# A change to a kernel

A Trainium2 kernel in raw Bass. Each change is traced through the code before it is run; then its result is given, and at the end why.

## The inputs

From the reference program:

~~~python
D_MODEL = 1024
BATCH = 1
SEQ = 256
DEPTH = 1
PLE_DIM = 256
GMLP_WIDTH = 1024
GMLP_GROUPS = 8
GMLP_CHUNK = 128
MOBA_HEADS = 8
MOBA_HEAD_DIM = 128
MOBA_WIDTH = MOBA_HEADS * MOBA_HEAD_DIM
MOBA_BLOCK = 256
MOBA_TOPK = 3
MOBA_QCHUNK = 32
REL_BUCKETS = 32
REL_MAX_DISTANCE = 1024
PEER_HEADS = 8
PEER_N_KEYS = 128
PEER_N_EXPERTS = PEER_N_KEYS * PEER_N_KEYS
PEER_TOPK = 16
PEER_KEY_DIM = 256
PEER_KEY_HALF = PEER_KEY_DIM // 2
PEER_TOK_CHUNK = 128
IN_WIDTHS = (GMLP_WIDTH, GMLP_WIDTH, MOBA_WIDTH, MOBA_WIDTH, MOBA_WIDTH, D_MODEL, D_MODEL)
IN_TOTAL = sum(IN_WIDTHS)
LN_EPS = 1e-5
NEG_INF = -1e30
_first_inputs = first_inputs
_narrow_inputs = first_inputs
DEPTH_2 = 2
N_MIXERS = 3
HEAD_DIM = 64
N_HEADS = D_MODEL // HEAD_DIM
D_FF = 4 * D_MODEL
ROPE_THETA = 10000.0
NORM_EPS = 1e-6
NEG_INF_2 = -1e30
NSA_KV_GROUPS = 4
NSA_CMP_LEN = 32
NSA_CMP_STRIDE = 16
NSA_CMP_HIDDEN = 4 * HEAD_DIM
NSA_SEL_LEN = 64
NSA_TOP_N = 16
NSA_WINDOW = 512
NSA_SEL_QBLOCK = 32
def setup_inputs(seed=0):
    out = dict(first_inputs(seed))
    for name, value in second_inputs(seed + 1).items():
        if name != "x":
            out[name + "_2"] = value
    for name, value in third_inputs(seed + 2).items():
        if name != "x":
            out[name + "_3"] = value
    return out
def setup_inputs(seed=0):
    import zlib
    import numpy as np
    out = dict(_drawn_inputs(seed))
    spreads = {}
    factors = {'norm_g_2': 8.0,
     'nsa_cmp_pos_2': 6.475,
     'fox_b_f_2': 3.433,
     'c_3': 3.462,
     'ada_w_3': 3.309,
     'ada_b_3': 8.0,
     'norm1_w_3': 8.0,
     'norm2_w_3': 8.0,
     'final_norm_w_3': 7.536,
     'm_w_in_3': 7.485,
     'm_i_bias_3': 24.396,
     'm_f_bias_3': 8.0,
     'm_conv_w_3': 8.0,
     'm_conv_b_3': 64.0,
     'm_norm_w_3': 8.0,
     'm_w_out_3': 7.55,
     'h_w_in_3': 6.355,
     'h_norm_w_3': 64.0,
     'h_w_out_3': 6.298,
     'ffn_w_gate_3': 6.019,
     'ffn_w_up_3': 5.619,
     'ffn_w_down_3': 5.657,
     'moe_router_3': 8.0,
     'moe_w_gate_3': 8.0,
     'moe_w_up_3': 7.524,
     'moe_w_down_3': 7.494}
    for name, (base, spread) in spreads.items():
        noise = np.random.default_rng([zlib.crc32(name.encode()), seed]).standard_normal(out[name].shape)
        drawn = base * np.exp(spread * noise) if base else spread * noise
        out[name] = jnp.asarray(drawn.astype(out[name].dtype))
    for name, factor in factors.items():
        out[name] = (out[name] * factor).astype(out[name].dtype)
    return out
~~~

## The kernel

This version passes the check below. Parts that the changes do not touch are left out, as marked.

~~~python
import math
from contextlib import ExitStack, contextmanager
import concourse.bass as bass
import numpy as np
from concourse import mybir
F32 = mybir.dt.float32
F32R = mybir.dt.float32r
BF16 = mybir.dt.bfloat16
U32 = mybir.dt.uint32
ALU = mybir.AluOpType
ACT = mybir.ActivationFunctionType
AX = mybir.AxisListType
P = 128
TOKENS = 256
TT = TOKENS // P
D = 1024
DK = D // P
CHUNK = 4096
RING = 4
WIDE = 512
NEG = -1e30
ALPHA = 2.0 ** 0.25
LN_EPS = 1e-5
RMS_EPS = 1e-6
# ... lines 25 to 31 left out
SLOTS = EXPERTS + EXTRA
# ... lines 33 to 144 left out
    bias = np.concatenate([toeplitz[:, :P, :P], toeplitz[:, P:, :]], 2).transpose(1, 0, 2).reshape(P, -1)
# ... lines 146 to 191 left out
    def __init__(self, eng, sem):
        self.eng, self.sem, self.n = eng, sem, 0
# ... lines 194 to 242 left out
    def wait(self, eng, c, turn=None):
# ... lines 244 to 250 left out
class Parts:
    SLOTS = 4
    def __init__(self, stream, kinds, hi, lo, high_ready, split, block_used):
        self.stream, self.hi, self.lo = stream, hi, lo
        self.high_ready, self.split, self.block_used = high_ready, split, block_used
        self.blocks = [(stream.taken + n, kind, q) for n, kind in enumerate(kinds) if kind != "." for q in range(4)]
        self.n_high = self.n_low = self.n_used = 0
# ... lines 258 to 283 left out
        c, _, q = self.blocks[b]
# ... lines 285 to 298 left out
def build(nc, d, widths, offsets):
    ctx = ExitStack()
    with ctx:
# ... lines 302 to 305 left out
        def sbuf(name, shape, dt=F32, mem=ctx):
            return mem.enter_context(buffer(name, shape, dt))
# ... lines 308 to 319 left out
        hT = sbuf("hT", [P, DK, TOKENS])
        n_cols = max(o + n for o, n in offsets["cols"].values())
        cols = sbuf("cols", [P, n_cols])
        ident = sbuf("ident", [P, P])
# ... lines 324 to 330 stand in the diff
        loaded = [ctx.enter_context(nc.semaphore(f"chunk_loaded_{i}")) for i in range(RING)]
        quarter_loaded = [ctx.enter_context(nc.semaphore(f"quarter_loaded_{i}")) for i in range(3)]
        used = ctx.enter_context(nc.semaphore("chunk_used"))
        row_used = ctx.enter_context(nc.semaphore("row_used"))
# ... lines 335 to 338 left out
        def col(name, n=0, rows=P):
            o = offsets["cols"][name][0] + n
            return cols[0:rows, o:o + 1]
# ... lines 342 to 345 left out
        def product_t(pe, rhs, blocks, at, ready, freed, banks=4):
# ... lines 347 to 360 left out
        def product_n(pe, lhsT, at, ready, freed, tiles=TT, k_tiles=DK):
# ... lines 362 to 375 left out
        PARTS = ("high_ready", "split", "block_used")
# ... lines 377 to 386 left out
        def parts_t(pe, weights, x_parts, at, ready, freed, x_ready=None):
# ... lines 388 to 404 left out
        def parts_n(pe, weights, x_parts, at, ready, freed, x_ready=None):
# ... lines 406 to 424 left out
        def bank_n(at, n=WIDE):
            return ps[:, 4 + 2 * (at % 2):6 + 2 * (at % 2), 0:n]
        ALL_T = [(n * P, P) for n in range(4)]
        def keep_warm(pe, n, bank):
            columns = ones[:].bitcast(BF16)
            for _ in range(n):
                pe.matmul(ps[:, bank, :], columns[:, 0:P], columns, start=True, stop=True, skip_group_check=True)
        def transposes(pe, src, ready, freed, blocks=DK, banks=4, first=0):
            for b in range(blocks):
# ... lines 434 to 437 left out
                last.then_inc(ready, 1)
        stats = sbuf("stats", [P, TT, 2, 6])
# ... lines 440 to 450 stand in the diff
        def halves(ap):
            return ap.rearrange("p (c n) -> p c n", c=2)
# ... lines 453 to 485 stand in the diff
# ... lines 486 to 497 left out
            dve.wait_ge(rstd_ready, 1)
            for t in range(TT):
                last = dve.scalar_tensor_tensor(out[:, t, :], y[:, t, :], rstd[:, t:t + 1], b, ALU.mult, ALU.add)
# ... lines 501 to 536 stand in the diff
                    else:
                        dve.wait_ge(self.act_hi, b // 2 + 1)
                        dve.tensor_tensor(self.parts[1][:, b, :], hT[:, b, :], self.parts[0][:, b, :],
                                          ALU.subtract).then_inc(self.ready, 1)
        with signals("x_loaded", "pool_step") as (x_loaded, pool_step), nc.Block() as block:
# ... lines 542 to 549 left out
            def _(pool):
# ... lines 551 to 556 stand in the diff
                pool.affine_select(out=ident[:], in_=ident[:], compare_op=ALU.not_equal, fill=1.0, base=0,
# ... lines 558 to 567 left out
        def mixers(mem):
# ... lines 569 to 581 left out
                def _(sp):
                    sp.dma_start(buf[:], d["mix"]).then_inc(params_loaded, 16)
                    stream.feed(sp, 10)
                    sp.dma_start(x[:], d["x"]).then_inc(x_loaded, 16)
                    sp.wait_ge(x_loaded, 16)
# ... lines 587 to 643 left out
                def _(sp):
                    sp.dma_start(buf_rel[:], d["rel"]).then_inc(rel_loaded, 16)
                    sp.wait_ge(rel_loaded, 16)
# ... lines 647 to 666 left out
                def _(pool):
                    for g in range(8):
                        pool.wait_ge(mixed_read, g + 1)
                        pool.tensor_tensor(uT[:, g, :], uT[:, g, :], gate[:, g % 2, :], ALU.mult).then_inc(gated, 1)
# ... lines 671 to 689 left out
            with signals("g_ready", "g_read", "t_ready", "t_read", "summed", "part_hi", "part_ready", "u_ready", *PARTS,
# ... lines 691 to 696 left out
                def _(sp):
                    stream.feed(sp, 8)
# ... lines 699 to 744 left out
                def _(pool):
                    for b in range(DK):
                        pool.wait_ge(t_read, DK + b + 1)
# ... lines 748 to 756 stand in the diff
                block = own.enter_context(nc.Block())
                @block.sync
                def _(sp):
                    sp.dma_start(buf_ln[:], d["ln1"]).then_inc(params_loaded, 16)
                    stream.feed(sp, 2)
# ... lines 762 to 771 left out
                def _(dve):
                    step = Chain(dve, dve_step)
                    weights.low(dve, 8)
                    for at in range(2):
                        dve.wait_ge(n_ready, at + 1)
                        for t in range(TT):
# ... lines 778 to 780 left out
                            if at == 1:
                                step(last)
                                dve.tensor_scalar(less_mean[:, t:t + 1], row_sum[:, t, 0:1], row_sum[:, t, 1:2], -1.0 / D,
                                                  ALU.add, ALU.mult).then_inc(mean_ready, 1)
# ... lines 785 to 798 stand in the diff
                act.wait_ge(turned, b + 1)
                act.activation(out[:, b, :], ps[:, b % 4, 0:TOKENS], ACT.Copy).then_inc(turned_read, 1)
        class HeadsT:
            SIGNALS = ("o_high_ready", "o_ready")
            def __init__(self, parts):
                self.parts = parts
            def begin(self, sems, mem):
                self.high_ready, self.ready = sems
            def turn(self, pe):
                pe.wait_ge(self.ready, 4)
            def high(self, act):
                for b in range(4):
                    act.activation(self.parts[0][:, 2 * b:2 * b + 2, :], ps[:, 4 + b, :].rearrange("p (k n) -> p k n", k=2),
                                   ACT.Copy).then_inc(self.high_ready, 1)
            def low(self, dve):
                for b in range(4):
                    dve.wait_ge(self.high_ready, b + 1)
                    o = slice(2 * b, 2 * b + 2)
                    dve.tensor_tensor(self.parts[1][:, o, :], ps[:, 4 + b, :].rearrange("p (k n) -> p k n", k=2),
                                      self.parts[0][:, o, :], ALU.subtract).then_inc(self.ready, 2)
            def operands(self, dve, weights):
# ... lines 820 to 827 stand in the diff
                    scored, scores_read, biased, exped, probs_ready, probs_turned, turned_copied, weighted, dve_step), \
                    ExitStack() as mem:
# ... lines 830 to 899 left out
        def feed_forward(kind, tiles, act_func, x_parts, gates=1, starts=True, stops=True, scale_by=None, work=None,
# ... lines 901 to 912 left out
            with signals("up_ready", "acted", "scaled_ready", "full_ready", "high_ready", "hidden_ready", "down_done",
# ... lines 914 to 1022 left out
                def _(act):
# ... lines 1024 to 1044 left out
                            split_down(j + 1, i)
# ... lines 1046 to 1056 stand in the diff
                        dve.wait_ge(up_hi_ready, later(j + 1, i))
                        dve.tensor_tensor(up_lo[:, j % 2, :], raw(j)[:, 0:n_up], up_hi[:, j % 2, :], ALU.subtract).then_inc(up_split, 1)
# ... lines 1059 to 1116 left out
                        step(j)
# ... lines 1118 to 1127 stand in the diff
            x_parts = token_parts(mem)
# ... lines 1129 to 1161 left out
                    def _(sp):
                        sp.dma_start(buf[:], d["peer"]).then_inc(params_loaded, 16)
                        stream.feed(sp, 7)
# ... lines 1165 to 1233 left out
                    def _(act):
                        for n in range(TT * groups // 4):
                            act.wait_ge(scored, n + 1)
                            act.activation(score[:, n // 4, n % 4 * 4:n % 4 * 4 + 4, :],
                                           ps[:, n % 4, :].rearrange("p (b n) -> p b n", b=4), ACT.Copy).then_inc(score_read, 1)
                    @block.gpsimd
                    def _(pool):
                        pool.iota(key_no[:], pattern=[[1, KEYS]], base=0, channel_multiplier=0,
                                  allow_small_or_imprecise_dtypes=True)
# ... lines 1243 to 1258 left out
                    def _(sp):
                        stream.feed(sp, len(SEARCH_CHUNKS))
                    @block.gpsimd
                    def _(pool):
                        pool.memset(cond_at[:], 0.0).then_inc(zeroed, 1)
                        pool.memset(one_at[:, 0:BAND - 1], 0.0)
                        pool.memset(one_at[:, BAND - 1:BAND], 1.0)
                        pool.memset(one_at[:, BAND:], 0.0)
# ... lines 1267 to 1343 left out
            with ExitStack() as dense:
# ... lines 1345 to 1353 left out
# ... lines 1354 to 1361 stand in the diff
                def _(sp):
                    for g in range(ADA_ROWS // BIAS_ROWS):
                        sp.dma_start(mod[g * BAND + ADA_ROWS:(g + 1) * BAND, :],
                                     d["ada"][g * BIAS_ROWS:(g + 1) * BIAS_ROWS, :]).then_inc(bias_loaded, 16)
                    sp.wait_ge(bias_loaded, 16 * (ADA_ROWS // BIAS_ROWS))
                @block.tensor
                def _(pe):
                    keep_warm(pe, 40, 0)
                @block.vector
                def _(dve):
                    step = Chain(dve, dve_step)
                    for t in range(TT):
# ... lines 1374 to 1388 stand in the diff
# ... lines 1389 to 1414 left out
                def _(sp):
                    stream.feed(sp, len(SPREAD_CHUNKS))
# ... lines 1417 to 1507 left out
        def early_down(acted_of, gates, work):
            full = work[:, 1]
            first = stream.taken
            with signals("full_ready", "high_ready", "hidden_ready", "down_done", "down_hi_ready", "down_split") as (
# ... lines 1512 to 1518 left out
                def _(sp):
                    stream.feed(sp, EARLY // 4)
# ... lines 1521 to 1561 left out
                def _(pe):
# ... lines 1563 to 1585 left out
# ... lines 1586 to 1598 stand in the diff
                if beside is not None:
                    beside.begin(sems[len(PARTS):])
# ... lines 1601 to 1603 left out
                    def _(sp):
                        stream.feed(sp, 2)
# ... lines 1606 to 1620 left out
                def _(act):
# ... lines 1622 to 1644 stand in the diff
                        mixer.operands(dve, weights)
                        dve.wait_ge(n_ready, 1)
# ... lines 1647 to 1673 stand in the diff
            x_parts = token_parts(mem)
            with ExitStack() as mix:
# ... lines 1676 to 1688 left out
                with signals("params_loaded", "t_ready", "t_read", "n_ready", "n_read", "pool_step", "rot_made", "rotated", "with_sin",
# ... lines 1690 to 1695 left out
                    norm = PreNorm(lambda b: col("norm_g", b), x_parts, sems[len(PARTS):], own)
                    block = own.enter_context(nc.Block())
                    @block.sync
                    def _(sp):
                        sp.dma_start(buf[:], d["nsa"]).then_inc(params_loaded, 16)
                        stream.feed(sp, 6)
                        sp.wait_ge(params_loaded, 16)
                    @block.tensor
                    def _(pe):
# ... lines 1705 to 1737 left out
# ... lines 1738 to 1745 stand in the diff
# ... lines 1746 to 1755 left out
                    def _(dve):
# ... lines 1757 to 1783 left out
# ... lines 1784 to 1790 stand in the diff
# ... lines 1791 to 1827 left out
                    def _(sp):
                        stream.feed(sp, 2)
# ... lines 1830 to 1968 left out
                attention(16, scores, logits, lambda i, g, s: v_tok[:, s, of(i)[2], 2 * of(i)[0] + g, :], out,
# ... lines 1970 to 1976 stand in the diff
            x_parts = token_parts(mem)
            with ExitStack() as mix:
# ... lines 1979 to 1986 left out
                with signals("params_loaded", "t_ready", "t_read", "n_ready", "n_read", "act_step", "dve_step", "summed",
# ... lines 1988 to 1991 left out
                    norm = PreNorm(lambda b: col("norm_g", 2 * DK + b), x_parts, sems[len(PARTS):], own, xhat=v)
# ... lines 1993 to 2002 left out
                    def _(pe):
# ... lines 2004 to 2025 left out
# ... lines 2026 to 2033 stand in the diff
                                act.activation(forget[:, 0], ps[0:HEADS_B, 0, 0:TOKENS], ACT.Identity,
                                               bias=col("b_f", rows=HEADS_B)).then_inc(t_read, 1)
# ... lines 2036 to 2052 left out
                    def _(dve):
# ... lines 2054 to 2073 left out
                        for n in range(2):
                            dve.wait_ge(n_ready, n + 1)
# ... lines 2076 to 2082 stand in the diff
                        pool.affine_select(out=pick[:], in_=pick[:], compare_op=ALU.not_equal, fill=-1.0, base=0,
# ... lines 2084 to 2100 left out
                          lambda i, a: i % 2 == 0)
# ... lines 2102 to 2113 stand in the diff
                    gated_y = mixer.squares
# ... lines 2115 to 2121 left out
                    def _(pe):
                        beside.select(pe)
                if mixer is not None:
                    @block.sync
                    def _(sp):
                        stream.feed(sp, 2)
# ... lines 2128 to 2135 left out
                def _(act):
                    if mixer is not None:
# ... lines 2138 to 2142 left out
                        for c in range(2):
# ... lines 2144 to 2155 stand in the diff
                        mixer.operands(dve, weights)
# ... lines 2157 to 2174 left out
                    def _(sp):
                        sp.dma_start(*ahead).then_inc(ahead_loaded, 16)
                        sp.wait_ge(ahead_loaded, 16)
        class GateRows:
            SIGNALS = ("repeated", "repeated_read")
            def __init__(self, layer, gates):
                self.rows = [layer * 12 + piece * 2 + half for piece in (2, 5) for half in range(2)]
                self.gates = [gate[:, half * WIDE:half * WIDE + WIDE] for gate in gates for half in range(2)]
# ... lines 2183 to 2196 left out
            def __init__(self, shifts, gates, gain):
                super().__init__(0, gates)
                self.shifts, self.gain = shifts, gain
# ... lines 2200 to 2226 left out
            def __init__(self, o, gate, first_w, parts):
                self.o, self.gate, self.first_w, self.parts = o, gate, first_w, parts
# ... lines 2229 to 2280 left out
        def mlstm(mem, x_parts, normalise):
# ... lines 2282 to 2290 left out
            with ExitStack() as conv, signals(
# ... lines 2292 to 2317 left out
                def _(sp):
                    stream.feed(sp, 7)
                @block.tensor
                def _(pe):
# ... lines 2322 to 2363 left out
                    for p in range(n_pairs):
# ... lines 2365 to 2369 left out
                        for h in (2 * p, 2 * p + 1):
                            pe.wait_ge(near_ready, h + 1)
                            pe.wait_ge(far_ready, h + 1)
                            for b in range(3):
                                last = pe.transpose(ps[:, 2 + h % 2, b * P:b * P + P], probs[h][:, b * P:b * P + P], ident[:])
                            last.then_inc(probs_turned, 1)
# ... lines 2376 to 2383 stand in the diff
                        if at in (4, 5):
                            act.activation(gate_t[:, at - 4], ps[lanes, at % 4, 0:TOKENS], ACT.Identity,
                                           bias=col("i_bias" if at == 4 else "f_bias", rows=HEADS_C)).then_inc(t_read, 1)
# ... lines 2387 to 2500 left out
                            dve.tensor_scalar(o, o, total[:, h, 0:1], None, ALU.mult).then_inc(near_ready, 1)
# ... lines 2502 to 2508 stand in the diff
            return HeadNorm(v, out_gate, 0, x_parts)
        def hgrn2(mem, normalise):
# ... lines 2511 to 2538 left out
            with own, signals("t_ready", "t_read", "n_ready", "n_read", "g_copied", "act_step", "dve_step", "diff_ready", "exped",
# ... lines 2540 to 2548 left out
                def _(sp):
                    stream.feed(sp, 8)
                @block.tensor
                def _(pe):
                    norm.turn(pe)
                    at = 0
                    for _ in range(4):
                        at = parts_t(pe, weights, x_parts, at, t_ready, t_read, norm.ready if at == 0 else None)
                    for n in range(4):
# ... lines 2558 to 2565 stand in the diff
# ... lines 2566 to 2588 left out
                def _(dve):
# ... lines 2590 to 2624 left out
# ... lines 2625 to 2631 stand in the diff
# ... lines 2632 to 2748 left out
        def mixture(normalise, scratch):
            with signals("logits_ready", "nat_ready", "nat_high", "nat_split", "shares_ready", "exped", "assigned_ready", "ranked",
# ... lines 2751 to 3068 left out
                def _(act):
# ... lines 3070 to 3116 left out
                    for g in range(tiles):
# ... lines 3118 to 3132 left out
                        if g + 1 < tiles:
# ... lines 3134 to 3139 stand in the diff
                    step = Chain(pool, pool_step)
                    pool.iota(number[:], pattern=[[1, EXPERTS]], base=0, channel_multiplier=0, allow_small_or_imprecise_dtypes=True)
                    pool.iota(position, pattern=[[1, P]], base=1, channel_multiplier=0, allow_small_or_imprecise_dtypes=True)
# ... lines 3143 to 3149 stand in the diff
                fox(own, buf_end)
# ... lines 3151 to 3172 left out
# ... lines 3173 to 3188 stand in the diff
                def _(sp):
                    for t in range(TT):
                        sp.wait_ge(normed, t + 1)
                        sp.dma_start(d["out"][:, t, :], x[:, t, :]).then_inc(stored, 16)
                    sp.wait_ge(stored, 16 * TT)
# ... lines 3194 to 3204 left out
    for section, parts in _param_layout(a).items():
# ... lines 3206 to 3224 left out
~~~

## The check

Each version is built for the chip and then run in the instruction-level simulator with its race detector on. The run must end, and the outputs must be finite and agree with the reference within bounds. A version can fail by a data race, a semaphore race, a deadlock, NaN or inf, wrong values, a read of memory that it has not written, or a refusal by the build. The simulator fills memory that was never written with NaN and refuses most reads of bytes that still belong to an earlier tile.

## Change 1, to the kernel above

~~~diff
--- before.py
+++ after.py
@@ -324,7 +324,8 @@
         ones = sbuf("ones", [P, TOKENS])
         mask = sbuf("mask", [P, TRI])
         eps_ln = sbuf("eps_ln", [P, 1])
-        minus_half = sbuf("minus_half", [P, 16])
+        eps_rms = sbuf("eps_rms", [P, 1])
+        minus_half = sbuf("minus_half", [P, TT])
         mod = sbuf("mod", [P, WIDE])
         band_row = sbuf("band_row", [P, BAND])
         ps = ctx.enter_context(nc.psum_tensor("ps", [P, 8, WIDE], F32))
@@ -440,11 +441,11 @@
         moments = sbuf("moments", [P, TT, 2])
         squares = sbuf("squares", [P, TT, 2])
         x_squares = sbuf("x_squares", [P, TT, 2])
-        x_square_parts = [1]
         row_sum = sbuf("row_sum", [P, TT, 2])
         less_mean = sbuf("less_mean", [P, TT])
         root_of_one = sbuf("root_of_one", [P, 1])
         spare = sbuf("spare", [P, TT])
+        x_root, y_root, first_half = moments[:, :, 0], moments[:, :, 1], spare
         rstd = sbuf("rstd", [P, TT])
         def y_banks(t):
             return ps[:, 4 + 2 * t:6 + 2 * t, :]
@@ -453,33 +454,33 @@
         def power(pool, var_ready, rstd_ready):
             pool.wait_ge(var_ready, 1)
             pool.tensor_tensor(rstd[:], spare[:], minus_half[:, 0:TT], ALU.pow).then_inc(rstd_ready, 1)
-        def token_powers(pool, var_ready, rstd_ready):
-            for t in range(TT):
-                pool.wait_ge(var_ready, t + 1)
-                pool.tensor_tensor(rstd[:, t:t + 1], spare[:, t:t + 1], minus_half[:, 0:1], ALU.pow).then_inc(rstd_ready, 1)
+        def warm_root(act):
+            act.activation(root_of_one[:], ones[:, 0:1], ACT.Sqrt)
+        def invert(dve, root, rooted, t, inverted):
+            dve.wait_ge(rooted, t + 1)
+            dve.reciprocal(rstd[:, t:t + 1], root[:, t:t + 1]).then_inc(inverted, 1)
+            dve.wait_ge(inverted, t + 1)
         def mean_square(act, out, of, to):
             return act.activation(out, of, ACT.Square, scale=D ** -0.5, accum_out=to)
-        def variance(dve, sums, t, parts):
-            if parts == 2:
-                return dve.tensor_scalar(spare[:, t:t + 1], sums[:, t, 0:1], sums[:, t, 1:2], RMS_EPS, ALU.add, ALU.add)
-            return dve.tensor_scalar(spare[:, t:t + 1], sums[:, t, 0:1], RMS_EPS, None, ALU.add)
-        def square_x(act, x_ready, junk, t):
+        def square_x(act, x_ready, junk, t, x_squared):
             act.wait_ge(x_ready, t + 1)
-            mean_square(act, junk[:, t, :], x[:, t, :], x_squares[:, t, 0:1])
-        def center(act, mean_ready, junk, squared):
+            mean_square(act, junk[:, t, :], x[:, t, :], x_squares[:, t, 0:1]).then_inc(x_squared, 1)
+            act.wait_ge(x_squared, t + 1)
+            act.activation(x_root[:, t:t + 1], x_squares[:, t, 0:1], ACT.Sqrt, bias=eps_rms[:])
+        def center(act, mean_ready, junk, squared, rooted):
             for t in range(TT):
                 act.wait_ge(mean_ready, t + 1)
                 act.activation(junk(t), halves(x[:, t, :]), ACT.Square, bias=less_mean[:, t:t + 1],
                                accum_out=squares[:, t, 0:1]).then_inc(squared, 1)
-        def norm_rows(dve, z, g, b, mean_ready, squared, var_ready, rstd_ready, weighed, normed):
+                act.wait_ge(squared, t + 1)
+                act.activation(y_root[:, t:t + 1], squares[:, t, 0:1], ACT.Sqrt, scale=1.0 / D, bias=eps_ln[:]).then_inc(rooted, 1)
+        def norm_rows(dve, z, g, b, mean_ready, rooted, inverted, weighed, normed):
             for t in range(TT):
                 dve.wait_ge(mean_ready, t + 1)
                 dve.scalar_tensor_tensor(z[:, t, :], x[:, t, :], less_mean[:, t:t + 1], g, ALU.add, ALU.mult).then_inc(weighed, 1)
-                dve.wait_ge(squared, t + 1)
-                dve.tensor_scalar(spare[:, t:t + 1], squares[:, t, 0:1], 1.0 / D, LN_EPS, ALU.mult, ALU.add).then_inc(var_ready, 1)
             for t in range(TT):
+                invert(dve, y_root, rooted, t, inverted)
                 dve.wait_ge(weighed, t + 1)
-                dve.wait_ge(rstd_ready, t + 1)
                 dve.scalar_tensor_tensor(x[:, t, :], z[:, t, :], rstd[:, t:t + 1], b, ALU.mult, ALU.add).then_inc(normed, 1)
         def layer_norm(dve, step, y, g, b, out, var_ready, rstd_ready, between=lambda n: None):
             for t in range(TT):
@@ -501,36 +502,43 @@
                 between(2 + t)
             return last
         class PreNorm:
-            SIGNALS = ("x_var_ready", "x_rstd_ready", "x_scaled", "x_turned", "x_turned_read", "x_act_hi",
-                       "x_part_hi", "x_part_ready")
-            def __init__(self, gain, x_parts, sems, mem, bias=None, xhat=None):
-                self.gain, self.bias, self.parts = gain, bias, x_parts
-                (self.var_ready, self.rstd_ready, self.scaled, self.turned, self.turned_read, self.act_hi,
-                 self.part_hi, self.ready) = sems
+            SIGNALS = ("x_inverted", "x_scaled", "x_turned", "x_turned_read", "x_act_hi", "x_part_hi", "x_part_ready")
+            def __init__(self, gain, x_parts, sems, mem, bias=None, xhat=None, whole=True):
+                self.gain, self.parts, self.whole = gain, x_parts, whole
+                self.bias = (lambda b: 0.0) if bias is None else bias
+                self.inverted, self.scaled, self.turned, self.turned_read, self.act_hi, self.part_hi, self.ready = sems
                 self.xhat = sbuf("xhat", [P, TT, D], mem=mem) if xhat is None else xhat
+            def turned_block(self, b):
+                return ps[:, b, 0:TOKENS]
             def scale(self, dve):
+                dve.reciprocal(rstd[:], x_root[:]).then_inc(self.inverted, 1)
+                dve.wait_ge(self.inverted, 1)
                 for t in range(TT):
-                    variance(dve, x_squares, t, x_square_parts[0]).then_inc(self.var_ready, 1)
+                    dve.tensor_scalar(self.xhat[:, t, :], x[:, t, :], rstd[:, t:t + 1], None, ALU.mult).then_inc(self.scaled, 1)
+            def turn(self, pe):
+                keep_warm(pe, 7, 0)
                 for t in range(TT):
-                    dve.wait_ge(self.rstd_ready, t + 1)
-                    dve.tensor_scalar(self.xhat[:, t, :], x[:, t, :], rstd[:, t:t + 1], None, ALU.mult).then_inc(self.scaled, 1)
-            def power(self, pool):
-                token_powers(pool, self.var_ready, self.rstd_ready)
-            def turn(self, pe):
-                keep_warm(pe, 11, 0)
-                pe.wait_ge(self.scaled, TT)
-                transposes(pe, self.xhat, self.turned, self.turned_read, first=4)
+                    pe.wait_ge(self.scaled, t + 1)
+                    for b in range(DK):
+                        last = pe.transpose(self.turned_block(b)[:, t * P:t * P + P], self.xhat[:, t, b * P:b * P + P], ident[:])
+                        if t == TT - 1:
+                            last.then_inc(self.turned, 1)
             def columns(self, act):
                 for b in range(DK):
                     act.wait_ge(self.turned, b + 1)
-                    bias = 0.0 if self.bias is None else self.bias(b)
-                    if b % 2 == 0 and self.parts is not None:
-                        act.activation(self.parts[0][:, b, :], ps[:, 4 + b % 4, 0:TOKENS], ACT.Identity, scale=self.gain(b),
-                                       bias=bias).then_inc(self.act_hi, 1)
-                    act.activation(hT[:, b, :], ps[:, 4 + b % 4, 0:TOKENS], ACT.Identity, scale=self.gain(b),
-                                   bias=bias).then_inc(self.turned_read, 1)
+                    if self.parts is not None and (not self.whole or b % 2 == 0):
+                        act.activation(self.parts[0][:, b, :], self.turned_block(b), ACT.Identity, scale=self.gain(b),
+                                       bias=self.bias(b)).then_inc(self.act_hi, 1)
+                    if self.whole:
+                        act.activation(hT[:, b, :], self.turned_block(b), ACT.Identity, scale=self.gain(b),
+                                       bias=self.bias(b)).then_inc(self.turned_read, 1)
             def split(self, dve):
                 for b in range(DK):
+                    if not self.whole:
+                        dve.wait_ge(self.act_hi, b + 1)
+                        dve.scalar_tensor_tensor(self.parts[1][:, b, :], self.turned_block(b), self.gain(b), self.parts[0][:, b, :],
+                                                 ALU.mult, ALU.subtract).then_inc(self.ready, 1)
+                        continue
                     dve.wait_ge(self.turned_read, b + 1)
                     if b % 2:
                         split_block(dve, hT, self.parts, b, self.part_hi, self.ready, b // 2)
@@ -551,6 +559,8 @@
                 step = Chain(pool, pool_step)
                 pool.memset(ones[:], 1.0)
                 pool.memset(minus_half[:], -0.5)
+                pool.memset(eps_ln[:], LN_EPS)
+                pool.memset(eps_rms[:], RMS_EPS)
                 pool.memset(mask[:], 0.0)
                 pool.memset(band_row[:], 0.0)
                 step(pool.memset(ident[:], 0.0))
@@ -748,9 +758,9 @@
                         pool.tensor_tensor(mT[:, b, :], mT[:, b, :], part_b[:, b, :], ALU.add).then_inc(summed, 1)
             projections.close()
             buf_ln, p = params("ln1", mem)
-            with signals("params_loaded", "n_ready", "n_read", "mean_ready", "squared", "var_ready", "rstd_ready", "dve_step",
+            with signals("params_loaded", "n_ready", "n_read", "mean_ready", "squared", "rooted", "inverted", "dve_step",
                          "weighed", "normed", "turned", "turned_read", *PARTS) as (
-                    params_loaded, n_ready, n_read, mean_ready, squared, var_ready, rstd_ready, dve_step,
+                    params_loaded, n_ready, n_read, mean_ready, squared, rooted, inverted, dve_step,
                     weighed, normed, turned, turned_read, *sems), ExitStack() as own:
                 weights = weight_parts("nn", sems, own)
                 z = hT[:].rearrange("p k n -> p (k n)").rearrange("p (t n) -> p t n", t=TT)
@@ -785,14 +795,13 @@
                             elif t == TT - 1:
                                 last.then_inc(n_read, 1)
                     dve.wait_ge(params_loaded, 16)
-                    norm_rows(dve, z, p["g"], p["b"], mean_ready, squared, var_ready, rstd_ready, weighed, normed)
-                @block.gpsimd
-                def _(pool):
-                    token_powers(pool, var_ready, rstd_ready)
+                    norm_rows(dve, z, p["g"], p["b"], mean_ready, rooted, inverted, weighed, normed)
                 @block.scalar
                 def _(act):
+                    weights.high(act, 4)
+                    warm_root(act)
                     weights.high(act, 8)
-                    center(act, mean_ready, lambda t: ps[:, 2 * t:2 * t + 2, :], squared)
+                    center(act, mean_ready, lambda t: ps[:, 2 * t:2 * t + 2, :], squared, rooted)
                     copy_turned(act, hT, turned, turned_read)
         def copy_turned(act, out, turned, turned_read):
             for b in range(DK):
@@ -820,8 +829,6 @@
                 weights.low(dve, 1)
                 self.low(dve)
                 weights.low(dve, 8)
-            def power(self, pool):
-                pass
         def attention(n, scores, logits, values, out, fresh, gate=None):
             with signals("scored", "scores_read", "biased", "exped", "probs_ready", "probs_turned", "turned_copied", "weighted",
                          "dve_step") as (
@@ -1046,11 +1053,13 @@
                     split_up(0)
                     if norm is not None:
                         norm.columns(act)
+                        act.activation(root_of_one[:], ones[:, 0:1], act_func)
                     split_up(1)
                     split_down(0)
                     run(act, step, tiles - 2)
                     for j in range(tiles - 2, tiles):
                         step(j)
+                    warm_root(act)
                 @block.vector
                 def _(dve):
                     def split_up(j, i=None):
@@ -1118,10 +1127,6 @@
                     if rows is not None:
                         dve.wait_ge(rows_summed, (len(LATE_ROWS) + 3) // 4)
                         dve.tensor_tensor(mod[:], mod[:], ps[:, 2, :], ALU.add)
-                if norm is not None:
-                    @block.gpsimd
-                    def _(pool):
-                        norm.power(pool)
         def peer(mem):
             expert = sbuf("expert", [P, 3, TOKENS], mem=mem)
             key_no = sbuf("key_no", [P, KEYS], mem=mem)
@@ -1354,8 +1359,8 @@
                 row_sums = sbuf("row_sums", [P, 4, WIDE], mem=dense)
                 feed_forward("peer", KEYS - EARLY, ACT.Gelu, x_parts, scale_by=gates, starts=False, work=work, ahead=(buf_2[:], d["ln2"]),
                              rows=(lambda k: cond_at[:, k, BAND - 1:BAND], one_at, row_sums))
-            with signals("bias_loaded", "mean_ready", "squared", "var_ready", "rstd_ready", "weighed", "normed", "dve_step") as (
-                    bias_loaded, mean_ready, squared, var_ready, rstd_ready, weighed, normed, dve_step), \
+            with signals("bias_loaded", "mean_ready", "squared", "rooted", "inverted", "weighed", "normed", "x_squared", "dve_step") as (
+                    bias_loaded, mean_ready, squared, rooted, inverted, weighed, normed, x_squared, dve_step), \
                     buffer("junk", [P, TT, D]) as junk, nc.Block() as block:
                 z = hT[:].rearrange("p k n -> p (k n)").rearrange("p (t n) -> p t n", t=TT)
                 @block.sync
@@ -1374,15 +1379,12 @@
                         o = halves(x[:, t, :])
                         step(dve.scalar_tensor_tensor(o, o, 1.0, y_banks(t), ALU.mult, ALU.add, accum_out=row_sum[:, t, 0:1]))
                         dve.tensor_scalar(less_mean[:, t:t + 1], row_sum[:, t, 0:1], -1.0 / D, None, ALU.mult).then_inc(mean_ready, 1)
-                    norm_rows(dve, z, p["g"], p["b"], mean_ready, squared, var_ready, rstd_ready, weighed, normed)
+                    norm_rows(dve, z, p["g"], p["b"], mean_ready, rooted, inverted, weighed, normed)
                 @block.scalar
                 def _(act):
-                    center(act, mean_ready, lambda t: halves(junk[:, t, :]), squared)
+                    center(act, mean_ready, lambda t: halves(junk[:, t, :]), squared, rooted)
                     for t in range(TT):
-                        square_x(act, normed, junk, t)
-                @block.gpsimd
-                def _(pool):
-                    token_powers(pool, var_ready, rstd_ready)
+                        square_x(act, normed, junk, t, x_squared)
         def load_gates(act, gates, slot, group):
             src = kept_gates.rearrange("b p (g n) -> b p g n", n=GROUP * SPAN)
             src = src[:, :, group, :] if type(group) is int else src[:, :, bass.ds(group, 1), :].rearrange("b p a n -> b p (a n)")
@@ -1586,13 +1588,12 @@
                     stream.taken += EARLY // 4
                     stream.pending = False
         def post_norm(g, mixer=None, beside=None):
-            with signals("n_ready", "n_read", "squared", "var_ready", "rstd_ready", "y_weighed", "x_ready", *PARTS,
+            with signals("n_ready", "n_read", "squared", "rooted", "inverted", "y_weighed", "x_ready", "x_squared", *PARTS,
                          *(mixer.SIGNALS if mixer else ()), *(beside.SIGNALS if beside else ())) as (
-                    n_ready, n_read, squared, var_ready, rstd_ready, y_weighed, x_ready, *sems), ExitStack() as own:
-                square_parts, first_weighed = (1, 0) if mixer is None else (2, 1)
+                    n_ready, n_read, squared, rooted, inverted, y_weighed, x_ready, x_squared, *sems), ExitStack() as own:
+                first_weighed = 0 if mixer is None else 1
                 weighed_y = sbuf("weighed_y", [P, TT, D], mem=own)
                 junk = sbuf("junk", [P, TT, D], mem=own)
-                x_square_parts[0] = 1
                 if mixer is not None:
                     weights = weight_parts("nn", sems[:len(PARTS)], own)
                     mixer.begin(sems[len(PARTS):], own)
@@ -1622,23 +1623,31 @@
                     if mixer is not None:
                         weights.high(act, 2)
                         mixer.high(act)
+                        weights.high(act, 4)
+                        warm_root(act)
                         weights.high(act, 8)
                         act.wait_ge(y_weighed, 1)
                         for t in range(TT):
-                            mean_square(act, junk[:, t, 0:WIDE], bank_n(0)[:, t, :], squares[:, t, 0:1])
+                            mean_square(act, junk[:, t, 0:WIDE], bank_n(0)[:, t, :], squares[:, t, 0:1]).then_inc(squared, 1)
+                        act.wait_ge(squared, TT)
+                        act.activation(first_half[:], squares[:, :, 0], ACT.Identity, bias=eps_rms[:]).then_inc(squared, 1)
                         act.wait_ge(n_ready, 2)
                     for t in range(TT):
                         if t == 1:
                             act.wait_ge(y_weighed, first_weighed + 1)
                         if mixer is not None:
-                            last = mean_square(act, junk[:, t, WIDE:], bank_n(1)[:, t, :], squares[:, t, 1:2])
+                            mean_square(act, junk[:, t, WIDE:], bank_n(1)[:, t, :], squares[:, t, 1:2]).then_inc(squared, 1)
+                            act.wait_ge(squared, TT + 2 + t)
+                            last = act.activation(y_root[:, t:t + 1], squares[:, t, 1:2], ACT.Sqrt, bias=first_half[:, t:t + 1])
                         else:
-                            last = mean_square(act, halves(junk[:, t, :]), y_banks(t), squares[:, t, 0:1])
-                        last.then_inc(squared, 1)
+                            mean_square(act, halves(junk[:, t, :]), y_banks(t), squares[:, t, 0:1]).then_inc(squared, 1)
+                            act.wait_ge(squared, t + 1)
+                            last = act.activation(y_root[:, t:t + 1], squares[:, t, 0:1], ACT.Sqrt, bias=eps_rms[:])
+                        last.then_inc(rooted, 1)
                     for t in range(TT):
                         if beside is not None:
                             beside.keep(act, t)
-                        square_x(act, x_ready, junk, t)
+                        square_x(act, x_ready, junk, t, x_squared)
                 @block.vector
                 def _(dve):
                     if mixer is not None:
@@ -1647,27 +1656,19 @@
                         dve.tensor_tensor(weighed_y[:, :, 0:WIDE], bank_n(0), spread(g[:, 0:WIDE], 1, TT), ALU.mult).then_inc(y_weighed, 1)
                         dve.wait_ge(n_ready, 2)
                     for t in (1, 0):
-                        if t == 0:
-                            dve.wait_ge(squared, 1)
-                            variance(dve, squares, 0, square_parts).then_inc(var_ready, 1)
                         if mixer is not None:
                             last = dve.tensor_tensor(weighed_y[:, t, WIDE:], bank_n(1)[:, t, :], g[:, WIDE:], ALU.mult)
                         else:
                             last = dve.tensor_tensor(halves(weighed_y[:, t, :]), y_banks(t), halves(g), ALU.mult)
                         last.then_inc(y_weighed, 1)
-                    dve.wait_ge(squared, 2)
-                    variance(dve, squares, 1, square_parts).then_inc(var_ready, 1)
                     dve.wait_ge(y_weighed, first_weighed + TT)
                     for t in range(TT):
-                        dve.wait_ge(rstd_ready, t + 1)
+                        invert(dve, y_root, rooted, t, inverted)
                         dve.scalar_tensor_tensor(x[:, t, :], weighed_y[:, t, :], rstd[:, t:t + 1], x[:, t, :], ALU.mult,
                                                  ALU.add).then_inc(x_ready, 1)
-                @block.gpsimd
-                def _(pool):
-                    if mixer is not None:
-                        mixer.power(pool)
-                    token_powers(pool, var_ready, rstd_ready)
-                    if beside is not None:
+                if beside is not None:
+                    @block.gpsimd
+                    def _(pool):
                         beside.gains(pool)
         def nsa(mem):
             buf, p = params("nsa", mem)
@@ -1738,8 +1739,9 @@
                         product_n(pe, hT, 1, n_ready, n_read)
                     @block.scalar
                     def _(act):
+                        weights.high(act, 2)
+                        norm.columns(act)
                         weights.high(act, 4)
-                        norm.columns(act)
                         for at in range(16):
                             weights.high(act, at + 4)
                             out = qk[:, at, :] if at < n_rope else v_cmp_t[:, at - n_rope, :]
@@ -1784,7 +1786,6 @@
                         dve.tensor_copy(branch[:].rearrange("p t h a -> p t (h a)"), bank_n(1, 48))
                     @block.gpsimd
                     def _(pool):
-                        norm.power(pool)
                         step = Chain(pool, pool_step)
                         pool.memset(rot[:], 0.0)
                         pool.memset(shift[:], 0.0)
@@ -1970,7 +1971,7 @@
                           lambda i, g: False, gate=gate)
                 post_norm(p["post1"], mixer=HeadsT(x_parts))
             feed_forward("relu2", MLP_TILES, ACT.Relu, x_parts,
-                         normalise=lambda *place: PreNorm(lambda b: col("norm_g", DK + b), x_parts, *place))
+                         normalise=lambda *place: PreNorm(lambda b: col("norm_g", DK + b), x_parts, *place, whole=False))
             post_norm(p["post2"])
         def fox(mem, buf_end):
             buf, p = params("fox", mem)
@@ -2026,8 +2027,9 @@
                         parts_n(pe, weights, x_parts, 1, n_ready, n_read)
                     @block.scalar
                     def _(act):
+                        weights.high(act, 2)
+                        norm.columns(act)
                         weights.high(act, 4)
-                        norm.columns(act)
                         for at in range(n_t):
                             act.wait_ge(t_ready, at + 1)
                             if at == 4:
@@ -2076,7 +2078,6 @@
                             dve.tensor_copy(v[:, :, n * WIDE:n * WIDE + WIDE], bank_n(n)).then_inc(n_read, 1)
                     @block.gpsimd
                     def _(pool):
-                        norm.power(pool)
                         step = Chain(pool, pool_step)
                         pool.wait_ge(norm.ready, DK)
                         step(pool.memset(pick[:], 0.0))
@@ -2102,12 +2103,11 @@
                 biases.close()
                 post_norm(p["post1"], mixer=HeadsT(x_parts))
             feed_forward("relu2", MLP_TILES, ACT.Relu, x_parts,
-                         normalise=lambda *place: PreNorm(lambda b: col("norm_g", 3 * DK + b), x_parts, *place))
+                         normalise=lambda *place: PreNorm(lambda b: col("norm_g", 3 * DK + b), x_parts, *place, whole=False))
         def add_gated(gate, mixer=None, beside=None, ahead=None):
-            with signals("n_ready", "n_read", "y_gated", "x_ready", "ahead_loaded", *PARTS, *(mixer.SIGNALS if mixer else ()),
+            with signals("n_ready", "n_read", "y_gated", "x_ready", "x_squared", "ahead_loaded", *PARTS, *(mixer.SIGNALS if mixer else ()),
                          *(beside.SIGNALS if beside else ())) as (
-                    n_ready, n_read, y_gated, x_ready, ahead_loaded, *sems), ExitStack() as own:
-                x_square_parts[0] = 1 if mixer is None else 2
+                    n_ready, n_read, y_gated, x_ready, x_squared, ahead_loaded, *sems), ExitStack() as own:
                 if mixer is not None:
                     weights = weight_parts("nn", sems[:len(PARTS)], own)
                     mixer.begin(sems[len(PARTS):], own)
@@ -2144,12 +2144,18 @@
                             o = slice(c * WIDE, c * WIDE + WIDE)
                             for t in range(TT):
                                 act.wait_ge(x_ready, 1 if c == 0 else 2 + t)
-                                mean_square(act, gated_y[:, t, o], x[:, t, o], x_squares[:, t, c:c + 1])
+                                mean_square(act, gated_y[:, t, o], x[:, t, o], x_squares[:, t, c:c + 1]).then_inc(x_squared, 1)
+                                if c == 1:
+                                    act.wait_ge(x_squared, TT + 2 + t)
+                                    act.activation(x_root[:, t:t + 1], x_squares[:, t, 1:2], ACT.Sqrt, bias=first_half[:, t:t + 1])
+                            if c == 0:
+                                act.wait_ge(x_squared, TT)
+                                act.activation(first_half[:], x_squares[:, :, 0], ACT.Identity, bias=eps_rms[:]).then_inc(x_squared, 1)
                         return
                     for t in range(TT):
                         if beside is not None:
                             beside.keep(act, t)
-                        square_x(act, x_ready, gated_y, t)
+                        square_x(act, x_ready, gated_y, t, x_squared)
                 @block.vector
                 def _(dve):
                     if mixer is not None:
@@ -2376,8 +2382,9 @@
                     values(n_pairs - 1)
                 @block.scalar
                 def _(act):
+                    weights.high(act, 2)
+                    norm.columns(act)
                     weights.high(act, 4)
-                    norm.columns(act)
                     act.wait_ge(pad_ready, 1)
                     for at in range(DK + 2):
                         act.wait_ge(t_ready, at + 1)
@@ -2502,7 +2509,6 @@
                 @block.gpsimd
                 def _(pool):
                     step = Chain(pool, pool_step)
-                    norm.power(pool)
                     step(pool.memset(pick[:], 0.0))
                     pool.affine_select(out=pick[:], in_=pick[:], compare_op=ALU.not_equal, fill=1.0, base=0,
                                        pattern=[[-1, HEADS_C], [0, P]], channel_multiplier=1).then_inc(pick_ready, 1)
@@ -2558,8 +2564,9 @@
                         parts_n(pe, weights, x_parts, n, n_ready, n_read)
                 @block.scalar
                 def _(act):
+                    weights.high(act, 2)
+                    norm.columns(act)
                     weights.high(act, 4)
-                    norm.columns(act)
                     for at in range(16):
                         out, func = (qT, ACT.Silu) if at < 8 else (log_f, ACT.Copy)
                         weights.high(act, at + 4)
@@ -2625,7 +2632,6 @@
                     keep(3)
                 @block.gpsimd
                 def _(pool):
-                    norm.power(pool)
                     pool.memset(k_dec[0][:, :, P:TOKENS], 0.0)
                     pool.memset(q_dec[0][:, :, 0:P], 0.0)
             with ExitStack() as att:
@@ -3134,6 +3140,7 @@
                             silu(g + 1)
                         if g + 3 < tiles:
                             up_high_of(g + 3, 1)
+                    warm_root(act)
                     slot_y_high(SLOTS - 1)
                 @block.gpsimd
                 def _(pool):
@@ -3143,7 +3150,6 @@
                     step(pool.memset(sooner, 1.0))
                     pool.affine_select(out=sooner, in_=sooner, compare_op=ALU.is_ge, fill=0.0, base=-1,
                                        pattern=[[1, P]], channel_multiplier=-1).then_inc(tables_ready, 1)
-                    norm.power(pool)
         def second_and_third(mem):
             buf_end, p_end = params("end", mem)
             with ExitStack() as own:
@@ -3173,16 +3179,12 @@
             mixture(lambda *place: norm(3, None, *place), buf_end)
             buf_last, p_last = params("last", mem)
             add_gated(gate(3), ahead=(buf_last[:], d["last"]))
-            with signals("var_ready", "rstd_ready", "normed", "stored") as (var_ready, rstd_ready, normed, stored), nc.Block() as block:
-                @block.gpsimd
-                def _(pool):
-                    token_powers(pool, var_ready, rstd_ready)
+            with signals("inverted", "normed", "stored") as (inverted, normed, stored), nc.Block() as block:
                 @block.vector
                 def _(dve):
+                    dve.reciprocal(rstd[:], x_root[:]).then_inc(inverted, 1)
+                    dve.wait_ge(inverted, 1)
                     for t in range(TT):
-                        variance(dve, x_squares, t, x_square_parts[0]).then_inc(var_ready, 1)
-                    for t in range(TT):
-                        dve.wait_ge(rstd_ready, t + 1)
                         dve.scalar_tensor_tensor(x[:, t, :], x[:, t, :], rstd[:, t:t + 1], p_last["norm_w"], ALU.mult,
                                                  ALU.mult).then_inc(normed, 1)
                 @block.sync
~~~

### Trace

1. Hunks in diff order.
- Constants: `eps_rms` is added, `minus_half` goes from [P,16] to [P,TT]. `x_root`/`y_root` alias `moments` columns 0 and 1, and `first_half` aliases `spare`.
- `token_powers` and `variance` go. `warm_root` and `invert` come. `square_x` and `center` take square roots on ScalarE, and `norm_rows` calls `invert` on VectorE.
- `PreNorm`: seven semaphores instead of eight, transposed blocks in banks 0..7 instead of 4..7, and a `whole=False` form.
- Pool setup: memsets of `eps_ln` and `eps_rms`.
- ln1 block: semaphores `rooted`/`inverted`, Pool block removed, `weights.high` split at 4.
- `HeadsT.power` is removed. `feed_forward` gains table warming on `root_of_one` and loses its Pool block.
- Peer end block: as ln1, plus `x_squared`.
- `post_norm`: roots on ScalarE; the VectorE waits on `squared` go; Pool block only with `beside`.
- nsa, fox, mlstm, hgrn2: `weights.high(act, 2)` before `norm.columns`; `norm.power` gone. relu2 norms get `whole=False`.
- `add_gated`: `x_squared`, `first_half`, `x_root`.
- mixture: `warm_root`. Final block: a reciprocal of `x_root`.

2. Are the constants written before use? `pool.memset(eps_ln[:], LN_EPS)` and `pool.memset(eps_rms[:], RMS_EPS)` stand in the first `nc.Block()`, with `ones`. Later blocks read them as [P,1] biases. `warm_root` reads `ones[:, 0:1]`, from the same block. The printed use `minus_half[:, 0:TT]` fits width 2. Any use in the left-out lines cannot be judged.

3. Does `first_half` arrive before its use in `add_gated`? With a mixer, c=0 gives `x_squared` 1 and 2. `act.wait_ge(x_squared, TT)` passes at 2, and the Identity makes it 3. c=1, t=0 makes 4 and waits for `TT + 2 + t` = 4, so all four increments are needed. t=1 makes 5 and waits for 5. The Sqrt reads column 1 plus first half plus eps, which is the mean square plus RMS_EPS. Without a mixer, `square_x` makes 1, waits 1, then makes 2, waits 2. The values are right.

4. The `post_norm` counts with a mixer are the same: `squared` 2, 3 after the Identity, then 4 and 5 against waits 4 and 5. Without a mixer they are 1 and 2 against `t + 1`. `rooted` gets 1 then 2 from the Sqrts. `invert` waits `rooted` t+1, increments `inverted`, and waits t+1 before `rstd` is used as a scalar. That covers the stale pointer-scalar hazard the Trainium skill describes in VectorE: DVE Perf Modes.

5. ln1 and the peer end. `center` squares t=0, makes `squared` 1, waits 1, writes `y_root[:, 0:1]`, and increments `rooted`; t=1 does the same with 2. The scale `1.0 / D` with `eps_ln` gives variance plus eps. `norm_rows` still waits `weighed` t+1 before reading `z`. The removed Pool blocks only served `var_ready`/`rstd_ready`, whose waits also go here.

6. `PreNorm.turn`. t=0 waits `scaled` 1 and writes columns 0..127 of banks 0..7. t=1 waits 2, writes columns 128..255 and increments `turned` once for each b. The increment of block b follows both halves, because TensorE matmuls complete in order. Eight banks hold eight blocks, so no reuse wait is needed inside `turn`. `keep_warm` writes bank 0 earlier on the same engine.

7. Can VectorE meet ScalarE on a bank in the new `whole=False` split? Block b=0 waits `act_hi` 1; a middle block, b=3, waits 4; the last waits 8. ScalarE increments `act_hi` for every b in this form and moves to the next bank. Its operands are one PSUM tensor, one SBUF tensor and a [P,1] gain, which is legal. With `whole=True`, VectorE works from `hT` after `turned_read`, as printed. No conflict in either form.

8. Do products overwrite banks 0..3 too soon? hgrn2's first `parts_t` gets `norm.ready`, but its loop and the first banks of `feed_forward` and mixture are left out. This remains an uncertainty and no finding rests on it.

9. Does `weights.high(act, 2)` before `columns` form a cycle? `columns` waits only on `turned`, which needs `scaled`. The cycle would need VectorE to ask for high block 3 or 4 before `norm.scale`. That order is in left-out lines. Undecided, no finding.

10. `post_norm` PSUM readers, no mixer (`post_norm(p["post2"])`). `y_banks(0)` is banks 4 and 5; `y_banks(1)` is banks 6 and 7. ScalarE starts at t=0 with `mean_square(act, halves(junk[:, t, :]), y_banks(t), squares[:, t, 0:1]).then_inc(squared, 1)`, reading banks 4 and 5. At t=1 it waits `y_weighed` 1, so VectorE has left banks 6 and 7. VectorE runs `for t in (1, 0)`: t=1 reads banks 6 and 7, then t=0 reads banks 4 and 5. The old code had `dve.wait_ge(squared, 1)` between these. The diff deletes it with `variance`. What now orders VectorE's banks 4 and 5 after ScalarE's?

11. The candidates: the next VectorE wait is `dve.wait_ge(y_weighed, first_weighed + TT)`, after both reads, and it waits on VectorE's own increments. The `invert` wait on `rooted` comes later still. ScalarE's wait is only at t=1, after its t=0 read. So nothing orders ScalarE's read of banks 4 and 5 against VectorE's read of them. Speed alone could separate them: VectorE first spends 1024 elements on banks 6 and 7. No semaphore does.

12. The mixer case: `bank_n(1)` is banks 6 and 7, with index t choosing 6 + t. Both engines pass `n_ready` 2. ScalarE t=0 reads bank 6. VectorE reads bank 7, then bank 6, again with no wait on `squared`. Bank 7 stays ordered: ScalarE's t=1 waits for `first_weighed + 1` = 2. The first half is ordered by `act.wait_ge(y_weighed, 1)`. The bank-6 pair has the same hole.

13. Do two reads matter? The Trainium skill, PSUM — Partial Sum Buffer, says ScalarE reads against VectorE reads on one bank and quadrant raise a collision and mostly return wrong data. It wants bank accesses guarded by semaphores. All 128 partitions are read by both, so quadrants do not separate them.

14. Remaining places: in the final block, `x_root` is written in the previous block and the reciprocal is waited on by `inverted` 1. In mixture, `warm_root` writes only `root_of_one`. Neither adds a fault.

15. Weighing. The semaphore counts and arithmetic close. The fault that stands is the deleted `dve.wait_ge(squared, 1)`: VectorE's t=0 multiply and ScalarE's t=0 square read the same PSUM banks unordered, first in nsa's mixer `post_norm`. It is possible rather than certain in time, but unordered on every schedule. Banks 0..3 in `PreNorm` come second, on unseen lines. The forecast is a PSUM bank conflict reported as a data race. A pass remains possible if only overlap in simulated time is reported.

Verdict before the run: it fails with a data race (chance of passing: 30 in 100).

### Result

The version failed with a data race.

~~~text
PsumBankConflict: PSUM bank conflict (core 0): Activation READ(ps) and the earlier DVE READ(ps) both use PSUM bank 6, partitions 0-31, and nothing orders them: the earlier instruction is DVE instruction #1660 and engine Activation is only synchronized with DVE instructions through #1658.
Prior Instruction I-14273 : DVE TensorTensor out=[dt.float32@weighed_y_set+512:[[2048, 128], [1, 512]]] in=[dt.float32@ps_set+3072:[[4096, 128], [1, 512]], dt.float32@params_nsa_set+1408:[[2944, 128], [1, 512]]] op=AluOpType.mult  update:S[y_weighed_18]++1
Current Instruction I-14228 : ACT Activation wait:S[n_ready_18]>=2 out=[dt.float32@junk_2_set+512:[[2048, 128], [1, 512]], dt.float32@squares_set+1:[[4, 128], [1, 1]]] in=[dt.float32@ps_set+3072:[[4096, 128], [1, 512]], 0, 0.03125, 0] func=ActivationFunctionType.Square  update:S[squared_18]++1
~~~

## Trying a fix

Step 12 found this, in the nsa `post_norm`: DVE #1660 is the t=0 multiply of `weighed_y[:, t, WIDE:]`, and the Activation is the t=0 `mean_square` into `squares[:, t, 1:2]`. Both read bank 6. ScalarE's last counted `y_weighed` covers DVE only through #1658.

~~~diff
--- before.py
+++ after.py
@@ -1657,4 +1657,6 @@
                         dve.wait_ge(n_ready, 2)
                     for t in (1, 0):
+                        if t == 0:
+                            dve.wait_ge(squared, 1 if mixer is None else TT + 2)
                         if mixer is not None:
                             last = dve.tensor_tensor(weighed_y[:, t, WIDE:], bank_n(1)[:, t, :], g[:, WIDE:], ALU.mult)
~~~

VectorE's t=0 read now follows ScalarE's: the mixer's `squared` reaches 4 only with that square, and without a mixer 1 does. ScalarE waits for the same count before its next increment, so no semaphore race follows. ScalarE's t=0 square needs no later VectorE work, so no cycle forms. The risk left is a hidden second fault, in `PreNorm` banks 0..7 or the order of `weights.high`, on unprinted lines. Chance of passing: 77 in 100.

The patched version passed the check.

The run confirms that the `squared` wait closes the conflict and that the check finds no second fault behind it; the patched version was not run on a chip. The patch cures the fault in both forms of `post_norm`, though the value 1 was not tested alone. It holds VectorE's t=0 multiply until ScalarE's t=0 square is done, an order that the kernel before the change also had.

## Why change 1 failed

The Trainium skill's PSUM page decides: two reads by ScalarE and VectorE on one bank and quadrant also collide. By that page, a chip on which they overlap raises `PSUM_COLLISION` and mostly reads wrong data, so it would be harmed (not run). Before the change, the `dve.wait_ge(squared, 1)` beside `variance` protected these reads, since `squared` then counted only the final squares.

The trace in hindsight. Step 12 decided it. Step 10 found the deleted wait, and step 11 showed that no later wait replaces it. The no-mixer hole of step 10 is the same fault, and the patched version closes it with the wait on 1. Steps 8 and 9 rested on left-out lines. The patched version keeps those parts and the simulator accepts them, so they caused no failure there; the chip is not settled by that. Step 15's hope that only timed overlap is reported was a guess, and the message says "nothing orders them".

To carry over. When a computation moves to another engine and its old waits are deleted, check whether a deleted wait also kept two engines from accessing one quadrant of one PSUM bank at the same time, two reads included. If the semaphore's increments changed, recount the value that a restored wait needs.
